# A change to a kernel

A Trainium2 kernel in Tile for eight cores. Each change is traced through the code before it is run; then its result is given, and at the end why.

## The inputs

From the reference program:

~~~python
D_MODEL = 1024
BATCH = 1
SEQ = 128
DEPTH = 1
DEC_BATCH = 1
DEC_SEQ = 1024
PAST_LEN = 256
GRID_W = 64
N_HEADS_A = 4
HEAD_K = 128
HEAD_V = 128
D_A = N_HEADS_A * HEAD_V
CONV_K = 5
CHUNK = 64
N_GROUPS_B = 4
POOL_WINDOWS = (2, 4, 8, 16)
D_B = 512
GROUP_B = D_B // N_GROUPS_B
D_FF = 2816
N_MOD = 6
EPS = 1e-6
D_IN = 4 * D_A + 4 * N_HEADS_A + D_B + 2 * D_MODEL
kernel_name = "hybrid_deltanet_pool_diffusion_step"
_drawn_inputs = setup_float32
def setup_float32(seed: int = 0) -> dict:
    key = jax.random.key(0)
    ks = jax.random.split(key, 24)
    f32 = jnp.float32
    def nrm(k, shape, scale):
        return jax.random.normal(k, shape, f32) * scale
    dt = jnp.exp(jax.random.uniform(ks[14], (DEPTH, 2, N_HEADS_A), f32, math.log(1e-3), math.log(1e-1)))
    return {
        'x_prompt': nrm(ks[0], (BATCH, SEQ, D_MODEL), 1.0),
        'x_sample': nrm(ks[1], (DEC_BATCH, DEC_SEQ, D_MODEL), 1.0),
        'state_delta': nrm(ks[2], (DEC_BATCH, DEPTH, 2, N_HEADS_A, HEAD_K, HEAD_V), HEAD_K ** -0.5),
        'c': nrm(ks[3], (DEC_BATCH, D_MODEL), 1.0),
        'c_ctx': nrm(ks[4], (D_MODEL,), 1.0),
        'w_mod': nrm(ks[5], (DEPTH, D_MODEL, N_MOD * D_MODEL), 0.5 * D_MODEL ** -0.5),
        'b_mod': nrm(ks[6], (DEPTH, N_MOD * D_MODEL), 0.01),
        'g_pre_mix': 1.0 + nrm(ks[7], (DEPTH, D_MODEL), 0.02),
        'g_post_mix': 1.0 + nrm(ks[8], (DEPTH, D_MODEL), 0.02),
        'g_pre_ffn': 1.0 + nrm(ks[9], (DEPTH, D_MODEL), 0.02),
        'g_post_ffn': 1.0 + nrm(ks[10], (DEPTH, D_MODEL), 0.02),
        'w_in': nrm(ks[11], (DEPTH, D_MODEL, D_IN), D_MODEL ** -0.5),
        'conv_w': nrm(ks[12], (DEPTH, CONV_K, 3 * D_A), CONV_K ** -0.5),
        'a_log': jnp.log(jax.random.uniform(ks[13], (DEPTH, 2, N_HEADS_A), f32, 1.0, 16.0)),
        'dt_bias': dt + jnp.log(-jnp.expm1(-dt)),
        'g_onorm': 1.0 + nrm(ks[15], (DEPTH, HEAD_V), 0.02),
        'w_a_proj': nrm(ks[16], (DEPTH, D_A, D_MODEL), D_A ** -0.5),
        'w_pool': nrm(ks[17], (DEPTH, N_GROUPS_B, GROUP_B, GROUP_B), GROUP_B ** -0.5),
        'pool_scale': 1.0 + nrm(ks[18], (DEPTH, D_B), 0.02),
        'w_b_proj': nrm(ks[19], (DEPTH, D_B, D_MODEL), D_B ** -0.5),
        'w_o': nrm(ks[20], (DEPTH, D_MODEL, D_MODEL), D_MODEL ** -0.5),
        'w_up': nrm(ks[21], (DEPTH, D_MODEL, 2 * D_FF), D_MODEL ** -0.5),
        'w_down': nrm(ks[22], (DEPTH, D_FF, D_MODEL), D_FF ** -0.5),
    }
def setup_float32(seed=0):
    import zlib
    import numpy as np
    out = dict(_drawn_inputs(seed))
    spreads = {}
    factors = {'state_delta': 5.954,
     'b_mod': 2.935,
     'g_post_mix': 8.0,
     'g_pre_ffn': 22.248,
     'g_post_ffn': 32.565,
     'g_onorm': 37.376,
     'pool_scale': 25.844}
    for name, (base, spread) in spreads.items():
        noise = np.random.default_rng([zlib.crc32(name.encode()), seed]).standard_normal(out[name].shape)
        drawn = base * np.exp(spread * noise) if base else spread * noise
        out[name] = __import__('jax').numpy.asarray(drawn.astype(out[name].dtype))
    for name, factor in factors.items():
        out[name] = (out[name] * factor).astype(out[name].dtype)
    return out
def setup_inputs():
    return {k: jnp.asarray(v).astype(jnp.bfloat16) for k, v in setup_float32(0).items()}
~~~

## The kernel

This version passes the check below. Parts that the changes do not touch are left out, as marked.

~~~python
import math
from contextlib import ExitStack
import numpy as np
import ml_dtypes
from concourse import mybir, bass
AF = mybir.ActivationFunctionType
ALU = mybir.AluOpType
AX = mybir.AxisListType
BF = mybir.dt.bfloat16
F32 = mybir.dt.float32
GROUPS = [list(range(8))]
EPS = 1e-6
NB = 10
INFLIGHT = 3
WINDOWS = (2, 4, 8, 16)
GRID = 64
LEVELS = (2, 4, 8, 16, 32, 64)
def input_shard_spec():
    tok = ("core_a", "core_b", "hbm")
    return {
        "x_prompt": (None, tok, None),
        "x_sample": (None, tok, None),
        "a_log": (None, "hbm", ("core_a", "core_b")),
        "dt_bias": (None, "hbm", ("core_a", "core_b")),
        "state_delta": (None, None, "hbm", ("core_a", "core_b"), None, None),
    }
def _dir_tables():
    i = np.arange(128)
    tabs = []
    for d in range(2):
        before = (lambda a, b: a < b) if d == 0 else (lambda a, b: a > b)
        a, b = i[:, None], i[None, :]
        eye = (a == b).astype(np.float32)
        uinc = (before(a, b) | (a == b)).astype(np.float32)
        su = before(b, a).astype(np.float32)
        neg = np.where(before(a, b) | (a == b), 0.0, -30000.0)
        def off(s):
            same = (a // (2 * s)) == (b // (2 * s))
            return (same & before(b // s, a // s)).astype(np.float32)
        t = [eye, np.ones((128, 128)), uinc, su, neg, (eye - off(1)).T]
        t += [eye - off(s) for s in LEVELS]
        tabs.append(np.stack(t, 1))
    return np.stack(tabs, 0).astype(ml_dtypes.bfloat16)
def _window(n, w):
    t = np.arange(n)
    lo = np.clip(t - w // 2, 0, n)
    hi = np.clip(t + (w - w // 2), 0, n)
    return lo, hi
def _pool_tables():
    rows = 1024 // GRID
    tab = np.zeros((4, 128, 10, 128), np.float32)
    inv = np.zeros((4, 128, 9), np.float32)
    for gi, w in enumerate(WINDOWS):
        lo, hi = _window(GRID, w)
        s = np.arange(GRID)
        acol = ((s[:, None] >= lo[None, :]) & (s[:, None] < hi[None, :])).astype(np.float32)
        rlo, rhi = _window(rows, w)
        for k in range(9):
            delta = k - 4
            for hi_ in range(2):
                for ho in range(2):
                    off = (2 * delta + hi_) - ho
                    if -(w // 2) <= off < w - w // 2:
                        tab[gi, hi_ * 64:hi_ * 64 + 64, k, ho * 64:ho * 64 + 64] = acol
        cnt = ((rhi - rlo)[:, None] * (hi - lo)[None, :]).reshape(8, 128)
        inv[gi, :, :8] = (1.0 / cnt).T
        plo, phi = _window(128, w)
        s = np.arange(128)
        tab[gi, :, 9, :] = ((s[:, None] >= plo[None, :]) & (s[:, None] < phi[None, :]))
        inv[gi, :, 8] = 1.0 / (phi - plo)
    return tab.astype(ml_dtypes.bfloat16), inv
SHARE = [("qin0", "mox"), ("qin1", "foG"), ("qin2", "moG"), ("diag", "fox"), ("qs0", "NTs"), ("qs1", "Bs"),
         ("qs2", "Sall"), ("xsn", "ysn"), ("xpn", "ypn"), ("mosq", "sq1", "fosq"), ("DT", "mg"), ("din", "ro"),
         ("dsend", "x1A")] + [("zz", "ya")] + [(f"y{c}", f"UW{c}") for c in range(9)] + \
        [(f"LQ{c}", f"prod{c}") for c in range(9)] + [(f"hT{c}", f"h2T{c}") for c in range(8)]
def kernel(tc, ins, outs):
    nc = tc.nc
    V, A, G, PE, SP = nc.vector, nc.scalar, nc.gpsimd, nc.tensor, nc.sync
    pid = nc.partition_id()
# ... lines 80 to 86 left out
    with ExitStack() as es:
        wp = es.enter_context(tc.sbuf_pool(name="wp", bufs=NB))
        sb = es.enter_context(tc.sbuf_pool(name="sb", bufs=1))
# ... lines 90 to 92 left out
        def T(shape, dt, name):
            return sb.tile(shape, dt, name=name, tag=share.get(name, name))
        def R(shape, dt, name):
            return rot.tile(shape, dt, name=name, tag=name)
        def PS(shape, dt=F32):
            return pd_.tile(shape, dt, name="ps", tag="ps")
        def PF(shape, dt=F32):
            return pf_.tile(shape, dt, name="pf", tag="pf")
        stream = []
        def bulk(out, in_):
            i = SP.dma_start(out=out, in_=in_)
            if len(stream) >= INFLIGHT:
                tc.add_manual_dep(i.ins, stream[-INFLIGHT].ins.name,
                                  mybir.DependencyInfo(mybir.DependencyClass.Sync, mybir.DependencyReason.DATA),
                                  reason="bounded weight stream")
            stream.append(i)
        def W(src, shape):
            t = wp.tile([128, 4096], BF, name="w", tag="w")
            n = int(np.prod(shape[1:]))
            v = t[:shape[0], :n]
            if len(shape) == 4:
                v = v.rearrange("p (a b c) -> p a b c", a=shape[1], b=shape[2])
                for q in range(shape[2]):
                    bulk(v[:, :, q, :], src[q])
                return v
            v = v.rearrange("p (a b) -> p a b", a=shape[1])
            half = max(1, shape[1] // 2)
            if n <= 2048:
                bulk(v, src)
            else:
                bulk(v[:, 0:half, :], src[:, 0:half, :])
                bulk(v[:, half:, :], src[:, half:, :])
            return v
        def exchange(items, mode, pats):
            with tc.collective(replica_groups=GROUPS, shared_outs=[t[2] for t in items], sems=len(items)) as cc:
                incs = []
                for (dst, src, _), sem, pat in zip(items, cc.sems, pats):
                    incs.append(cc.remote_dma_broadcast_einops(dst, src, remote_sem=sem, **{mode: pat}))
                for (dst, src, whole), sem, inc in zip(items, cc.sems, incs):
                    cc.wait_inc(sem, inc, acquire=[whole])
        xs = T([128, 1024], BF, "xs")
        xp = T([16, 1024], BF, "xp")
        SP.dma_start(out=xs[:], in_=ins["x_sample"][0])
        SP.dma_start(out=xp[:], in_=ins["x_prompt"][0])
        cT = T([128, 2, 8], BF, "cT")
        SP.dma_start(out=cT[:, 0, :], in_=ins["c_ctx"][:].rearrange("(p t) -> p t", p=128))
        SP.dma_start(out=cT[:, 1, :], in_=ins["c"][0].rearrange("(p t) -> p t", p=128))
        dtab_d = nc.inline_tensor(_dir_tables(), name="dtab")
        idt = T([128, 128], BF, "idt")
        SP.dma_start(out=idt[:], in_=dtab_d[0, :, 0, :])
        ident = idt[:]
        wmod = ins["w_mod"][0].rearrange("(p t) c -> p t c", p=128)
        def load_mod(j):
            return W(wmod[:, :, bass.ds(pid * 256 + j * 2048, 256)], [128, 8, 256])
        w_m0 = load_mod(0)
        vec = T([80, 128], BF, "vec")
        vec2 = T([20, 128], BF, "vec2")
        SP.dma_start(out=vec[0:48, :], in_=ins["b_mod"][0].rearrange("(a b) -> a b", b=128))
        for k, nm in enumerate(("g_pre_mix", "g_post_mix", "g_pre_ffn", "g_post_ffn")):
            SP.dma_start(out=vec[48 + 8 * k:56 + 8 * k, :], in_=ins[nm][0].rearrange("(a b) -> a b", b=128))
        w_in = ins["w_in"][0].rearrange("(t p) c -> p t c", p=128)
        w_ab = T([128, 8, 16], BF, "w_ab")
        SP.dma_start(out=w_ab[:], in_=w_in[:, :, 2048:2064])
        w_qkv = [W(w_in[:, :, 512 * k:512 * k + 512], [128, 8, 512]) for k in range(3)]
        SP.dma_start(out=vec2[0:4, :], in_=ins["pool_scale"][0].rearrange("(a b) -> a b", b=128))
        SP.dma_start(out=vec2[4:5, :], in_=ins["g_onorm"][:, :])
        for part in range(3):
            SP.dma_start(out=vec2[5 + 5 * part:10 + 5 * part, :],
                         in_=ins["conv_w"][0][:, bass.ds(h * 128 + part * 512, 128)])
        aldt = T([128, 2], BF, "aldt")
        SP.dma_start(out=aldt[:, 0:1], in_=ins["a_log"][0].partition_broadcast(128).rearrange("p a b -> p (a b)"))
        SP.dma_start(out=aldt[:, 1:2], in_=ins["dt_bias"][0].partition_broadcast(128).rearrange("p a b -> p (a b)"))
        tab = T([128, 12, 128], BF, "tab")
        bulk(tab[:], dtab_d[bass.ds(d, 1)].rearrange("o p t f -> p (o t) f"))
        _, ones, uinc, su, neg, n1t = (tab[:, k, :] for k in range(6))
        w_u = W(w_in[:, :, 2064:2576], [128, 8, 512])
        ptab_np, inv_np = _pool_tables()
        ptab_d = nc.inline_tensor(ptab_np, name="ptab")
        inv_d = nc.inline_tensor(inv_np, name="pinv")
        ptab = T([128, 10, 128], BF, "ptab")
        pinv = T([128, 9], F32, "pinv")
        bulk(ptab[:], ptab_d[bass.ds(h, 1)].rearrange("o p t f -> p (o t) f"))
        SP.dma_start(out=pinv[:], in_=inv_d[bass.ds(h, 1)].rearrange("o p t -> p (o t)"))
        w_m1 = load_mod(1)
        w_m2 = load_mod(2)
        s0 = T([128, 128], BF, "s0")
        SP.dma_start(out=s0[:], in_=ins["state_delta"][0, 0, 0, 0])
        w_pool = T([64, 8, 128], BF, "w_pool")
        bulk(w_pool[:], ins["w_pool"][0].rearrange("g (f c) e -> c (g f) e", c=64))
        w_z = W(w_in[:, :, 1536:2048], [128, 8, 512])
        w_g = [W(w_in[:, :, 2576 + 512 * k:2576 + 512 * k + 512], [128, 8, 512]) for k in range(4)]
        w_b = W(ins["w_b_proj"][0].rearrange("(t p) c -> p t c", p=128), [128, 4, 1024])
        w_a = W(ins["w_a_proj"][0].rearrange("(t p) c -> p t c", p=128), [128, 4, 1024])
        w_o = [W(ins["w_o"][0].rearrange("(t p) c -> p t c", p=128)[:, 4 * k:4 * k + 4, :], [128, 4, 1024]) for k in range(2)]
        wu = ins["w_up"][0].rearrange("(t p) c -> p t c", p=128)
        wd = ins["w_down"][0].rearrange("(t p) c -> p t c", p=128)
        epst = T([128, 1], F32, "epst")
        V.memset(epst[:], EPS)
        mhalf = T([128, 2], F32, "mhalf")
# ... lines 192 to 201 left out
        def mod_piece(j, w):
            pm = PF([128, 2, 2])
            for t2 in range(2):
                for t in range(8):
                    PE.matmul(pm[:, t2, :], w[:, t, t2 * 128:t2 * 128 + 128], sil[:, t, :], start=(t == 0), stop=(t == 7))
            mine = T([128, 4], F32, f"mmine{j}")
            V.tensor_copy(mine[:], pm[:].rearrange("p a b -> p (a b)"))
            every = T([128, 8, 4], F32, f"mevery{j}")
            exchange([(every[:], mine[:], every[:])], "repeat", ["R p f -> S p R f"])
            sl = modT[:, 16 * j:16 * j + 16, :]
            V.tensor_tensor(sl, every[:].rearrange("p r (t c) -> p (r t) c", c=2),
                            vT[:, 16 * j:16 * j + 16].unsqueeze(2).to_broadcast([128, 16, 2]), ALU.add)
        def fold(name, mod0, g0, plus_one):
            t = T([128, 8, 2], F32, name)
            V.scalar_tensor_tensor(t[:], modT[:, mod0:mod0 + 8, :], 1.0 if plus_one else 0.0,
                                   vT[:, g0:g0 + 8].unsqueeze(2).to_broadcast([128, 8, 2]), ALU.add, ALU.mult)
            return t
        def seg(c):
            return slice(0, 16) if c == 0 else slice(16, 144)
        pv = PF([128, 80], BF)
# ... lines 222 to 227 left out
        xsn = T([128, 1024], BF, "xsn")
        xpn = T([16, 1024], BF, "xpn")
# ... lines 230 to 236 left out
        hT = [T([128, 144], BF, f"hT{k}") for k in range(8)]
# ... lines 238 to 256 left out
                      pab[:, 0, :].rearrange("p (k d h) -> p h d k", k=2, d=2))
        V.tensor_copy(ab_p[:].rearrange("p (h d) k -> p h d k", d=2),
                      pab[0:16, 1, :].rearrange("p (k d h) -> p h d k", k=2, d=2))
        abinp = T([128, 2], F32, "abinp")
        abins = T([128, 8, 2], F32, "abins")
        exchange([(abins[:], ab_s[:], abins[:]), (abinp[:], ab_p[:], abinp[:])], "rearrange",
                 ["R p S f -> S p R f", "R p S f -> S (R p) f"])
        qin = [T([128, 1028], BF, f"qin{k}") for k in range(3)]
        qinp = [T([128, 132], BF, f"qinp{k}") for k in range(3)]
        for part in range(3):
            for t_, n in ((qin[part], 1028), (qinp[part], 132)):
                G.memset(t_[:, 0:2], 0.0)
                G.memset(t_[:, n - 2:n], 0.0)
        for part in range(3):
            qs = T([128, 8, 128], BF, f"qs{part}")
            qp = T([128, 8, 16], BF, f"qp{part}")
            for hh in range(2):
                pq = PS([128, 2, 144])
                for k in range(2):
                    c0 = (2 * hh + k) * 128
                    for t in range(8):
                        PE.matmul(pq[:, k, :], w_qkv[part][:, t, c0:c0 + 128], hT[t][:], start=(t == 0), stop=(t == 7))
                o1 = qs[:, 4 * hh:4 * hh + 4, :].rearrange("p (h d) f -> p h d f", d=2)
                o2 = qp[:, 4 * hh:4 * hh + 4, :].rearrange("p (h d) f -> p h d f", d=2)
                i1 = pq[:, :, 16:144].unsqueeze(2).to_broadcast([128, 2, 2, 128])
                i2 = pq[:, :, 0:16].unsqueeze(2).to_broadcast([128, 2, 2, 16])
                if hh == 0:
                    A.copy(o1, i1)
                    A.copy(o2, i2)
                else:
                    V.tensor_copy(o1, i1)
                    V.tensor_copy(o2, i2)
            exchange([(qin[part][:, 2:1026].rearrange("p (r f) -> p r f", r=8), qs[:], qin[part][:]),
                      (qinp[part][:, 2:130].rearrange("p (r f) -> p r f", r=8), qp[:], qinp[part][:])], "rearrange",
                     ["R p S f -> S p R f"] * 2)
        pv2 = PF([128, 20], BF)
        PE.transpose(pv2[:], vec2[:], ident[0:20, 0:20])
        V.tensor_copy(vT[:, 80:100], pv2[:])
        aldf = T([128, 2], F32, "aldf")
        V.tensor_copy(aldf[:], aldt[:])
        nexp = T([128, 1], F32, "nexp")
        A.activation(nexp[:], aldf[:, 0:1], AF.Exp)
        V.tensor_scalar(nexp[:], nexp[:], -1.0, None, ALU.mult)
        X = T([128, 2, 9], F32, "X")
# ... lines 301 to 308 left out
        sp = T([128, 2, 9], F32, "sp")
# ... lines 310 to 313 left out
        V.tensor_copy(gf[:], gb[:])
        pg = PS([128, 3, 9])
        PE.matmul(pg[:, 0, :], uinc, gb[:], start=True, stop=True)
        PE.matmul(pg[:, 1, :], su, gb[:], start=True, stop=True)
        PE.matmul(pg[:, 2, :], ones, gb[:], start=True, stop=True)
        E = T([128, 5, 9], F32, "E")
        V.tensor_scalar(E[:, 2, :], sp[:, 1, :], -0.5, None, ALU.mult)
        V.tensor_scalar(E[:, 1, :], pg[:, 0, :], -0.5 * math.log(128.0), None, ALU.add)
        V.tensor_tensor(E[:, 3, :], pg[:, 0, :], E[:, 2, :], ALU.add)
        V.tensor_tensor(E[:, 4, :], pg[:, 1, :], E[:, 2, :], ALU.add)
        V.tensor_copy(E[:, 0, :], pg[:, 2, :])
        M6 = T([128, 6, 9], F32, "M6")
        A.activation(M6[:, 0:5, :], E[:], AF.Exp)
        V.memset(M6[:, 5, :], 128.0 ** -0.5)
        DT = T([128, 9, 128], BF, "DT")
        for g in range(3):
            pd = PS([128, 3, 128])
# ... lines 331 to 336 left out
        diag = T([128, 15, 128], BF, "diag")
        for k in range(15):
            if k % 3 == 2:
                G.tensor_scalar(diag[:, k, :], ident, vT[:, 85 + k:86 + k], None, ALU.mult)
            else:
                V.tensor_scalar(diag[:, k, :], ident, vT[:, 85 + k:86 + k], None, ALU.mult)
        ILT = [T([128, 3, 128], BF, f"ILT{g}") for g in range(3)]
        LQs, VK, QD = [], [], []
        for c in range(9):
            g, k = c // 3, c % 3
            pc = PS([128, 384])
            src, off = (qin, 128 * c) if c < 8 else (qinp, 0)
            for part in range(3):
                for j in range(5):
                    PE.matmul(pc[:, 128 * part:128 * part + 128], src[part][:, off + j:off + j + 128],
                              diag[:, 5 * part + j, :], start=(j == 0), stop=(j == 4))
            y = T([128, 384], BF, f"y{c}")
            last_silu = A.activation(y[:], pc[:], AF.Silu)
            ssq = T([128, 2], F32, f"ssq{c}")
            jk = R([128, 128], BF, "jk")
            A.activation(jk[:], y[:, 0:128], AF.Square, accum_out=ssq[:, 0:1])
            jk = R([128, 128], BF, "jk")
            A.activation(jk[:], y[:, 128:256], AF.Square, accum_out=ssq[:, 1:2])
            rr = T([128, 2], F32, f"rr{c}")
            V.tensor_scalar(rr[:], ssq[:], EPS, None, ALU.add)
            G.tensor_tensor(rr[:], rr[:], mhalf[:], ALU.pow)
            sc = T([128, 5], F32, f"sc{c}")
            V.tensor_scalar(sc[:, 2:5], M6[:, 2:5, c], rr[:, 1:2], None, ALU.mult)
            V.tensor_scalar(sc[:, 0:1], M6[:, 5:6, c], rr[:, 0:1], None, ALU.mult)
            V.tensor_scalar(sc[:, 1:2], M6[:, 1:2, c], rr[:, 0:1], None, ALU.mult)
            kq = R([128, 2, 128], BF, f"kq{k}")
            V.tensor_scalar(kq[:, 0, :], y[:, 128:256], sc[:, 2:3], None, ALU.mult)
            V.tensor_scalar(kq[:, 1, :], y[:, 0:128], sc[:, 0:1], None, ALU.mult)
            LQ = T([128, 2, 128], BF, f"LQ{c}")
            LQs.append(LQ)
            vk = T([128, 2, 128], BF, f"vk{c}")
            VK.append(vk)
            qd = T([128, 128], BF, f"qd{c}")
            QD.append(qd)
            pk = PS([128, 2, 128], BF)
            PE.transpose(pk[:, 0, :], kq[:, 0, :], ident)
            PE.transpose(pk[:, 1, :], kq[:, 1, :], ident)
            kqT = R([128, 2, 128], BF, f"kqT{k}")
            V.tensor_copy(kqT[:], pk[:])
            pG = PS([128, 2, 128])
            PE.matmul(pG[:], kqT[:, 0, :], kqT[:], start=True, stop=True)
            V.tensor_tensor(ILT[g][:, k, :], pG[:, 0, :], DT[:, c, :], ALU.mult)
            V.tensor_tensor(LQ[:, 0, :], pG[:, 1, :], DT[:, c, :], ALU.mult)
            G.tensor_scalar(vk[:, 0, :], y[:, 256:384], M6[:, 2, c:c + 1], None, ALU.mult)
            V.tensor_scalar(vk[:, 1, :], y[:, 128:256], sc[:, 3:4], -1.0, ALU.mult, ALU.mult)
            A.mul(LQ[:, 1, :], y[:, 128:256], sc[:, 4:5])
            A.mul(qd[:], y[:, 0:128], sc[:, 1:2])
        TT, TM = [None] * 3, [None] * 3
        for g in range(3):
            G.affine_select(out=ILT[g][:], in_=ILT[g][:], pattern=[[0, 3], [1, 128]], compare_op=ALU.not_equal,
# ... lines 392 to 421 left out
        NTs = T([128, 8, 128], BF, "NTs")
        Bs = T([128, 8, 128], BF, "Bs")
        UWs, QeTs = [None] * 9, [None] * 9
        order = [0, 7, 1, 6, 2, 5, 3, 4, 8]
        for c in order:
# ... lines 427 to 429 left out
            UW = T([128, 2, 128], BF, f"UW{c}")
# ... lines 431 to 433 left out
        for c in order:
            UW = UWs[c]
# ... lines 436 to 440 left out
            slot = d * (7 - 2 * c) + c
            PE.matmul(pB[:, 1, :], UW[:, 1, :], LQs[c][:, 1, :], start=True, stop=True)
            V.tensor_copy(Bs[:, bass.ds(slot, 1), :].rearrange("p o f -> p (o f)"), pB[:, 0, :])
            V.scalar_tensor_tensor(NTs[:, bass.ds(slot, 1), :].rearrange("p o f -> p (o f)"), ident,
                                   M6[:, 0, c:c + 1], pB[:, 1, :], ALU.mult, ALU.add)
            pQ = PS([128, 128])
            PE.matmul(pQ[:], UW[:, 1, :], LQs[c][:, 0, :], start=True, stop=False)
            PE.matmul(pQ[:], QD[c][:], ident, start=False, stop=True)
            QeT = T([128, 128], BF, f"QeT{c}")
            A.copy(QeT[:], pQ[:])
            QeTs[c] = QeT
        Sall = T([128, 8, 128], BF, "Sall")
        S = s0
        for p in range(8):
            G.tensor_copy(Sall[:, bass.ds(d * (7 - 2 * p) + p, 1), :].rearrange("p o f -> p (o f)"), S[:])
            if p < 7:
# ... lines 457 to 459 left out
                S = T([128, 128], BF, f"S{p}")
# ... lines 461 to 481 left out
        for t in range(8):
            PE.matmul(pu2[:], hT[t][:, 0:16], w_u[:, t, :], start=(t == 0), stop=(t == 7))
        up_ = T([16, 8, 64], BF, "up_")
        A.copy(up_[:].rearrange("p s c -> p (s c)"), pu2[:])
        uin = T([128, 8, 64], BF, "uin")
        uinp = T([128, 64], BF, "uinp")
        exchange([(uin[:], us[:], uin[:]), (uinp[:], up_[:], uinp[:])], "rearrange",
                 ["R p S f -> S p R f", "R p S f -> S (R p) f"])
        mod_piece(1, w_m1)
        mod_piece(2, w_m2)
        G1 = fold("G1", 16, 56, False)
        A2 = fold("A2", 32, 64, True)
# ... lines 494 to 508 left out
        for t in range(8):
            PE.transpose(pdt[:, t, :], dn[:, t, :], ident)
        V.tensor_copy(dsend[:, :, 16:144], pdt[:])
        pdt2 = PF([64, 128], BF)
        PE.transpose(pdt2[:], dn[:, 8, :], ident)
        V.tensor_copy(dsend[:, :, 0:16], pdt2[:].rearrange("p (r f) -> p r f", r=8))
        din = T([64, 8, 144], BF, "din")
        exchange([(din[:], dsend[:], din[:])], "rearrange", ["R p S f -> S p R f"])
        sall = T([128, 8, 128], BF, "sall")
        exchange([(sall[:], st[:], sall[:])], "repeat", ["R p f -> S p R f"])
        oin = T([128, 8, 144], BF, "oin")
        exchange([(oin[:], osend[:], oin[:])], "rearrange", ["R p S f -> S p R f"])
        zz = T([128, 4, 144], BF, "zz")
        sg = T([128, 16, 144], BF, "sg")
        for m in range(10):
            pz = PF([128, 2, 144])
# ... lines 525 to 565 left out
        ro = T([128, 4, 144], F32, "ro")
# ... lines 567 to 578 left out
        mg = T([128, 8, 144], BF, "mg")
        for m in range(4):
# ... lines 581 to 587 left out
            V.tensor_tensor(mg[:, 2 * m:2 * m + 2, :], tmp[:], tb[:, 2 * m:2 * m + 2, :], ALU.add)
        def rms(sq, name):
            pr = PS([128, 144])
            for t in range(8):
                PE.matmul(pr[:], ones, sq[:, t, :], start=(t == 0), stop=(t == 7))
            r32 = T([128, 144], F32, name + "r32")
            r = T([128, 144], BF, name + "r")
            A.activation(r32[:], pr[:], AF.Sqrt, scale=1.0 / 1024, bias=epst[:])
            V.reciprocal(r32[:], r32[:])
            V.tensor_copy(r[:], r32[:])
            return r
        def out_proj(nk, lhs, rhs, Gv, res, name):
            yG = T([128, 8, 144], BF, name + "G")
            sq = T([128, 8, 144], BF, name + "sq")
# ... lines 602 to 620 left out
        sq1 = T([128, 8, 144], BF, "sq1")
# ... lines 622 to 650 left out
        ysn = T([128, 1024], BF, "ysn")
        ypn = T([16, 1024], BF, "ypn")
# ... lines 653 to 659 left out
        ya_h = [wp.tile([128, 8, 512], BF, name="yall", tag="w") for _ in range(2)]
        yp_h = [wp.tile([16, 8, 512], BF, name="ypall", tag="w") for _ in range(2)]
        for dd in range(2):
            SP.dma_start(out=new_state[0, 0, dd].rearrange("h k v -> k h v"),
                         in_=sall[:].rearrange("p (h d) f -> p h d f", d=2)[:, :, dd, :])
        exchange([(ya_h[0][:], ysn[:, 0:512], ya_h[0][:]), (ya_h[1][:], ysn[:, 512:1024], ya_h[1][:]),
                  (yp_h[0][:], ypn[:, 0:512], yp_h[0][:]), (yp_h[1][:], ypn[:, 512:1024], yp_h[1][:])], "repeat", ["R p f -> S p R f"] * 4)
        for k in range(2):
            SP.dma_start(out=y_sample[0].rearrange("(r p) f -> p r f", r=8)[:, :, 512 * k:512 * k + 512], in_=ya_h[k][:])
            SP.dma_start(out=y_prompt[0].rearrange("(r p) f -> p r f", r=8)[:, :, 512 * k:512 * k + 512], in_=yp_h[k][:])
~~~

## The check

Each version is built for the chip and then run in the instruction-level simulator with its race detector on. The run must end, and the outputs must be finite and agree with the reference within bounds. A version can fail by a data race, a semaphore race, a deadlock, NaN or inf, wrong values, a read of memory that it has not written, or a refusal by the build. The simulator fills memory that was never written with NaN and refuses most reads of bytes that still belong to an earlier tile. Tile gives a tile its slot at its first write; tiles of one tag take their slots in the order in which the code first writes them, while other ready work may be reordered; a deadlock over slots is found when the kernel is built. The race detector takes semaphore waits and drains, with what follows from them, as order. Queue order serves between TensorE's matmuls and transposes, except in the row-tile case below; on another engine it does not order a compute instruction's write after an earlier compute instruction's read, whatever the distance. It also counts as data races, when nothing orders them, two engines on one PSUM bank and 32-partition quadrant, reads included; two matmuls from different row tiles of one tiling mode into one bank and quadrant; and two Pool instructions in which different Q7 cores both read or both write the same 16 partitions, the cores being counted from each operand's start partition. A wait on an engine's compute instruction covers its earlier compute instructions. Most reads of SBUF or PSUM bytes last written under another tensor's name are refused, padding included.

## Change 1, to the kernel above

~~~diff
--- before.py
+++ after.py
@@ -10,8 +10,8 @@
 F32 = mybir.dt.float32
 GROUPS = [list(range(8))]
 EPS = 1e-6
-NB = 10
-INFLIGHT = 3
+NB = 9
+INFLIGHT = 4
 WINDOWS = (2, 4, 8, 16)
 GRID = 64
 LEVELS = (2, 4, 8, 16, 32, 64)
@@ -69,8 +69,8 @@
         tab[gi, :, 9, :] = ((s[:, None] >= plo[None, :]) & (s[:, None] < phi[None, :]))
         inv[gi, :, 8] = 1.0 / (phi - plo)
     return tab.astype(ml_dtypes.bfloat16), inv
-SHARE = [("qin0", "mox"), ("qin1", "foG"), ("qin2", "moG"), ("diag", "fox"), ("qs0", "NTs"), ("qs1", "Bs"),
-         ("qs2", "Sall"), ("xsn", "ysn"), ("xpn", "ypn"), ("mosq", "sq1", "fosq"), ("DT", "mg"), ("din", "ro"),
+SHARE = [("mox", "fox"), ("diag", "foG", "moG"), ("qs0", "NTs"), ("qs1", "Bs"),
+         ("qs2", "Sall"), ("xsn", "ysn"), ("xpn", "ypn"), ("mosq", "sq1", "fosq"), ("DT", "mg"),
          ("dsend", "x1A")] + [("zz", "ya")] + [(f"y{c}", f"UW{c}") for c in range(9)] + \
         [(f"LQ{c}", f"prod{c}") for c in range(9)] + [(f"hT{c}", f"h2T{c}") for c in range(8)]
 def kernel(tc, ins, outs):
@@ -99,12 +99,16 @@
         def PF(shape, dt=F32):
             return pf_.tile(shape, dt, name="pf", tag="pf")
         stream = []
+        hold = []
+        def after(i, other, why):
+            tc.add_manual_dep(i.ins, other.ins.name,
+                              mybir.DependencyInfo(mybir.DependencyClass.Sync, mybir.DependencyReason.DATA), reason=why)
         def bulk(out, in_):
             i = SP.dma_start(out=out, in_=in_)
             if len(stream) >= INFLIGHT:
-                tc.add_manual_dep(i.ins, stream[-INFLIGHT].ins.name,
-                                  mybir.DependencyInfo(mybir.DependencyClass.Sync, mybir.DependencyReason.DATA),
-                                  reason="bounded weight stream")
+                after(i, stream[-INFLIGHT], "bounded weight stream")
+            while hold:
+                after(i, hold.pop(), "weights yield to an exchange")
             stream.append(i)
         def W(src, shape):
             t = wp.tile([128, 4096], BF, name="w", tag="w")
@@ -112,80 +116,75 @@
             v = t[:shape[0], :n]
             if len(shape) == 4:
                 v = v.rearrange("p (a b c) -> p a b c", a=shape[1], b=shape[2])
-                for q in range(shape[2]):
-                    bulk(v[:, :, q, :], src[q])
+                for k in range(0, 8, 4):
+                    for q in range(shape[2]):
+                        bulk(v[:, k:k + 4, q, :], src[q][:, k:k + 4, :])
                 return v
             v = v.rearrange("p (a b) -> p a b", a=shape[1])
-            half = max(1, shape[1] // 2)
-            if n <= 2048:
-                bulk(v, src)
-            else:
-                bulk(v[:, 0:half, :], src[:, 0:half, :])
-                bulk(v[:, half:, :], src[:, half:, :])
+            step = max(1, 1024 // shape[2])
+            for k in range(0, shape[1], step):
+                bulk(v[:, k:k + step, :], src[:, k:k + step, :])
             return v
+        mev = [T([128, 8, 4], F32, f"mevery{j}") for j in range(3)]
+        abinp = T([128, 2], F32, "abinp")
+        abins = T([128, 8, 2], F32, "abins")
+        qin = [T([128, 1028], BF, f"qin{k}") for k in range(3)]
+        qinp = [T([128, 132], BF, f"qinp{k}") for k in range(3)]
+        uin = T([128, 8, 64], BF, "uin")
+        uinp = T([128, 64], BF, "uinp")
+        din = T([64, 8, 144], BF, "din")
+        sall = T([128, 8, 128], BF, "sall")
+        oin = T([128, 8, 144], BF, "oin")
+        for part in range(3):
+            for t_, n in ((qin[part], 1028), (qinp[part], 132)):
+                G.memset(t_[:, 0:2], 0.0)
+                G.memset(t_[:, n - 2:n], 0.0)
+        landing = [t_[:] for t_ in mev + [abins, abinp] + qin + qinp + [uin, uinp, din, sall, oin]]
+        coll = ExitStack()
+        cc = coll.enter_context(tc.collective(replica_groups=GROUPS, shared_outs=landing, sems=11))
+        free_sems = list(cc.sems)
         def exchange(items, mode, pats):
-            with tc.collective(replica_groups=GROUPS, shared_outs=[t[2] for t in items], sems=len(items)) as cc:
-                incs = []
-                for (dst, src, _), sem, pat in zip(items, cc.sems, pats):
-                    incs.append(cc.remote_dma_broadcast_einops(dst, src, remote_sem=sem, **{mode: pat}))
-                for (dst, src, whole), sem, inc in zip(items, cc.sems, incs):
-                    cc.wait_inc(sem, inc, acquire=[whole])
+            sem = free_sems.pop(0)
+            total = 0
+            for (dst, src, _), pat in zip(items, pats):
+                total += cc.remote_dma_broadcast_einops(dst, src, remote_sem=sem, **{mode: pat})
+            cc.wait_inc(sem, total, acquire=[t[2] for t in items])
         xs = T([128, 1024], BF, "xs")
         xp = T([16, 1024], BF, "xp")
+        cT = T([128, 2, 8], BF, "cT")
+        A.dma_start(out=cT[:, 0, :], in_=ins["c_ctx"][:].rearrange("(p t) -> p t", p=128))
+        A.dma_start(out=cT[:, 1, :], in_=ins["c"][0].rearrange("(p t) -> p t", p=128))
+        wmod = ins["w_mod"][0].rearrange("(p t) c -> p t c", p=128)
+        def load_mod(j):
+            return W(wmod[:, :, bass.ds(pid * 256 + j * 2048, 256)], [128, 8, 256])
+        w_m0 = load_mod(0)
         SP.dma_start(out=xs[:], in_=ins["x_sample"][0])
         SP.dma_start(out=xp[:], in_=ins["x_prompt"][0])
-        cT = T([128, 2, 8], BF, "cT")
-        SP.dma_start(out=cT[:, 0, :], in_=ins["c_ctx"][:].rearrange("(p t) -> p t", p=128))
-        SP.dma_start(out=cT[:, 1, :], in_=ins["c"][0].rearrange("(p t) -> p t", p=128))
         dtab_d = nc.inline_tensor(_dir_tables(), name="dtab")
         idt = T([128, 128], BF, "idt")
         SP.dma_start(out=idt[:], in_=dtab_d[0, :, 0, :])
         ident = idt[:]
-        wmod = ins["w_mod"][0].rearrange("(p t) c -> p t c", p=128)
-        def load_mod(j):
-            return W(wmod[:, :, bass.ds(pid * 256 + j * 2048, 256)], [128, 8, 256])
-        w_m0 = load_mod(0)
         vec = T([80, 128], BF, "vec")
         vec2 = T([20, 128], BF, "vec2")
-        SP.dma_start(out=vec[0:48, :], in_=ins["b_mod"][0].rearrange("(a b) -> a b", b=128))
+        A.dma_start(out=vec[0:48, :], in_=ins["b_mod"][0].rearrange("(a b) -> a b", b=128))
         for k, nm in enumerate(("g_pre_mix", "g_post_mix", "g_pre_ffn", "g_post_ffn")):
-            SP.dma_start(out=vec[48 + 8 * k:56 + 8 * k, :], in_=ins[nm][0].rearrange("(a b) -> a b", b=128))
+            A.dma_start(out=vec[48 + 8 * k:56 + 8 * k, :], in_=ins[nm][0].rearrange("(a b) -> a b", b=128))
         w_in = ins["w_in"][0].rearrange("(t p) c -> p t c", p=128)
         w_ab = T([128, 8, 16], BF, "w_ab")
         SP.dma_start(out=w_ab[:], in_=w_in[:, :, 2048:2064])
         w_qkv = [W(w_in[:, :, 512 * k:512 * k + 512], [128, 8, 512]) for k in range(3)]
-        SP.dma_start(out=vec2[0:4, :], in_=ins["pool_scale"][0].rearrange("(a b) -> a b", b=128))
-        SP.dma_start(out=vec2[4:5, :], in_=ins["g_onorm"][:, :])
+        tab = T([128, 12, 128], BF, "tab")
+        bulk(tab[:], dtab_d[bass.ds(d, 1)].rearrange("o p t f -> p (o t) f"))
+        _, ones, uinc, su, neg, n1t = (tab[:, k, :] for k in range(6))
+        aldt = T([128, 2], BF, "aldt")
         for part in range(3):
             SP.dma_start(out=vec2[5 + 5 * part:10 + 5 * part, :],
                          in_=ins["conv_w"][0][:, bass.ds(h * 128 + part * 512, 128)])
-        aldt = T([128, 2], BF, "aldt")
+        SP.dma_start(out=vec2[0:4, :], in_=ins["pool_scale"][0].rearrange("(a b) -> a b", b=128))
+        SP.dma_start(out=vec2[4:5, :], in_=ins["g_onorm"][:, :])
         SP.dma_start(out=aldt[:, 0:1], in_=ins["a_log"][0].partition_broadcast(128).rearrange("p a b -> p (a b)"))
         SP.dma_start(out=aldt[:, 1:2], in_=ins["dt_bias"][0].partition_broadcast(128).rearrange("p a b -> p (a b)"))
-        tab = T([128, 12, 128], BF, "tab")
-        bulk(tab[:], dtab_d[bass.ds(d, 1)].rearrange("o p t f -> p (o t) f"))
-        _, ones, uinc, su, neg, n1t = (tab[:, k, :] for k in range(6))
         w_u = W(w_in[:, :, 2064:2576], [128, 8, 512])
-        ptab_np, inv_np = _pool_tables()
-        ptab_d = nc.inline_tensor(ptab_np, name="ptab")
-        inv_d = nc.inline_tensor(inv_np, name="pinv")
-        ptab = T([128, 10, 128], BF, "ptab")
-        pinv = T([128, 9], F32, "pinv")
-        bulk(ptab[:], ptab_d[bass.ds(h, 1)].rearrange("o p t f -> p (o t) f"))
-        SP.dma_start(out=pinv[:], in_=inv_d[bass.ds(h, 1)].rearrange("o p t -> p (o t)"))
-        w_m1 = load_mod(1)
-        w_m2 = load_mod(2)
-        s0 = T([128, 128], BF, "s0")
-        SP.dma_start(out=s0[:], in_=ins["state_delta"][0, 0, 0, 0])
-        w_pool = T([64, 8, 128], BF, "w_pool")
-        bulk(w_pool[:], ins["w_pool"][0].rearrange("g (f c) e -> c (g f) e", c=64))
-        w_z = W(w_in[:, :, 1536:2048], [128, 8, 512])
-        w_g = [W(w_in[:, :, 2576 + 512 * k:2576 + 512 * k + 512], [128, 8, 512]) for k in range(4)]
-        w_b = W(ins["w_b_proj"][0].rearrange("(t p) c -> p t c", p=128), [128, 4, 1024])
-        w_a = W(ins["w_a_proj"][0].rearrange("(t p) c -> p t c", p=128), [128, 4, 1024])
-        w_o = [W(ins["w_o"][0].rearrange("(t p) c -> p t c", p=128)[:, 4 * k:4 * k + 4, :], [128, 4, 1024]) for k in range(2)]
-        wu = ins["w_up"][0].rearrange("(t p) c -> p t c", p=128)
-        wd = ins["w_down"][0].rearrange("(t p) c -> p t c", p=128)
         epst = T([128, 1], F32, "epst")
         V.memset(epst[:], EPS)
         mhalf = T([128, 2], F32, "mhalf")
@@ -206,7 +205,7 @@
                     PE.matmul(pm[:, t2, :], w[:, t, t2 * 128:t2 * 128 + 128], sil[:, t, :], start=(t == 0), stop=(t == 7))
             mine = T([128, 4], F32, f"mmine{j}")
             V.tensor_copy(mine[:], pm[:].rearrange("p a b -> p (a b)"))
-            every = T([128, 8, 4], F32, f"mevery{j}")
+            every = mev[j]
             exchange([(every[:], mine[:], every[:])], "repeat", ["R p f -> S p R f"])
             sl = modT[:, 16 * j:16 * j + 16, :]
             V.tensor_tensor(sl, every[:].rearrange("p r (t c) -> p (r t) c", c=2),
@@ -257,16 +256,8 @@
                       pab[:, 0, :].rearrange("p (k d h) -> p h d k", k=2, d=2))
         V.tensor_copy(ab_p[:].rearrange("p (h d) k -> p h d k", d=2),
                       pab[0:16, 1, :].rearrange("p (k d h) -> p h d k", k=2, d=2))
-        abinp = T([128, 2], F32, "abinp")
-        abins = T([128, 8, 2], F32, "abins")
         exchange([(abins[:], ab_s[:], abins[:]), (abinp[:], ab_p[:], abinp[:])], "rearrange",
                  ["R p S f -> S p R f", "R p S f -> S (R p) f"])
-        qin = [T([128, 1028], BF, f"qin{k}") for k in range(3)]
-        qinp = [T([128, 132], BF, f"qinp{k}") for k in range(3)]
-        for part in range(3):
-            for t_, n in ((qin[part], 1028), (qinp[part], 132)):
-                G.memset(t_[:, 0:2], 0.0)
-                G.memset(t_[:, n - 2:n], 0.0)
         for part in range(3):
             qs = T([128, 8, 128], BF, f"qs{part}")
             qp = T([128, 8, 16], BF, f"qp{part}")
@@ -275,7 +266,7 @@
                 for k in range(2):
                     c0 = (2 * hh + k) * 128
                     for t in range(8):
-                        PE.matmul(pq[:, k, :], w_qkv[part][:, t, c0:c0 + 128], hT[t][:], start=(t == 0), stop=(t == 7))
+                        v_mm = PE.matmul(pq[:, k, :], w_qkv[part][:, t, c0:c0 + 128], hT[t][:], start=(t == 0), stop=(t == 7))
                 o1 = qs[:, 4 * hh:4 * hh + 4, :].rearrange("p (h d) f -> p h d f", d=2)
                 o2 = qp[:, 4 * hh:4 * hh + 4, :].rearrange("p (h d) f -> p h d f", d=2)
                 i1 = pq[:, :, 16:144].unsqueeze(2).to_broadcast([128, 2, 2, 128])
@@ -284,13 +275,35 @@
                     A.copy(o1, i1)
                     A.copy(o2, i2)
                 else:
-                    V.tensor_copy(o1, i1)
                     V.tensor_copy(o2, i2)
+                    v_sent = V.tensor_copy(o1, i1)
             exchange([(qin[part][:, 2:1026].rearrange("p (r f) -> p r f", r=8), qs[:], qin[part][:]),
                       (qinp[part][:, 2:130].rearrange("p (r f) -> p r f", r=8), qp[:], qinp[part][:])], "rearrange",
                      ["R p S f -> S p R f"] * 2)
+        ptab_np, inv_np = _pool_tables()
+        ptab_d = nc.inline_tensor(ptab_np, name="ptab")
+        inv_d = nc.inline_tensor(inv_np, name="pinv")
+        ptab = T([128, 10, 128], BF, "ptab")
+        pinv = T([128, 9], F32, "pinv")
+        hold.append(v_sent)
+        bulk(ptab[:], ptab_d[bass.ds(h, 1)].rearrange("o p t f -> p (o t) f"))
+        SP.dma_start(out=pinv[:], in_=inv_d[bass.ds(h, 1)].rearrange("o p t -> p (o t)"))
+        w_z = W(w_in[:, :, 1536:2048], [128, 8, 512])
+        w_m1 = load_mod(1)
+        w_m2 = load_mod(2)
+        s0 = T([128, 128], BF, "s0")
+        SP.dma_start(out=s0[:], in_=ins["state_delta"][0, 0, 0, 0])
+        w_pool = T([64, 8, 128], BF, "w_pool")
+        bulk(w_pool[:], ins["w_pool"][0].rearrange("g (f c) e -> c (g f) e", c=64))
+        w_g = [W(w_in[:, :, 2576 + 512 * k:2576 + 512 * k + 512], [128, 8, 512]) for k in range(4)]
+        w_b = W(ins["w_b_proj"][0].rearrange("(t p) c -> p t c", p=128), [128, 4, 1024])
+        w_a = W(ins["w_a_proj"][0].rearrange("(t p) c -> p t c", p=128), [128, 4, 1024])
+        w_o = [W(ins["w_o"][0].rearrange("(t p) c -> p t c", p=128)[:, 4 * k:4 * k + 4, :], [128, 4, 1024]) for k in range(2)]
+        wu = ins["w_up"][0].rearrange("(t p) c -> p t c", p=128)
+        wd = ins["w_down"][0].rearrange("(t p) c -> p t c", p=128)
         pv2 = PF([128, 20], BF)
-        PE.transpose(pv2[:], vec2[:], ident[0:20, 0:20])
+        with tc.issue_after(v_mm.ins):
+            PE.transpose(pv2[:], vec2[:], ident[0:20, 0:20])
         V.tensor_copy(vT[:, 80:100], pv2[:])
         aldf = T([128, 2], F32, "aldf")
         V.tensor_copy(aldf[:], aldt[:])
@@ -317,14 +330,14 @@
         PE.matmul(pg[:, 1, :], su, gb[:], start=True, stop=True)
         PE.matmul(pg[:, 2, :], ones, gb[:], start=True, stop=True)
         E = T([128, 5, 9], F32, "E")
-        V.tensor_scalar(E[:, 2, :], sp[:, 1, :], -0.5, None, ALU.mult)
-        V.tensor_scalar(E[:, 1, :], pg[:, 0, :], -0.5 * math.log(128.0), None, ALU.add)
-        V.tensor_tensor(E[:, 3, :], pg[:, 0, :], E[:, 2, :], ALU.add)
-        V.tensor_tensor(E[:, 4, :], pg[:, 1, :], E[:, 2, :], ALU.add)
-        V.tensor_copy(E[:, 0, :], pg[:, 2, :])
+        V.tensor_scalar(E[:, 1, :], sp[:, 1, :], -0.5, None, ALU.mult)
+        V.tensor_scalar(E[:, 0, :], pg[:, 0, :], -0.5 * math.log(128.0), None, ALU.add)
+        V.tensor_tensor(E[:, 2, :], pg[:, 0, :], E[:, 1, :], ALU.add)
+        V.tensor_tensor(E[:, 3, :], pg[:, 1, :], E[:, 1, :], ALU.add)
+        V.tensor_copy(E[:, 4, :], pg[:, 2, :])
         M6 = T([128, 6, 9], F32, "M6")
-        A.activation(M6[:, 0:5, :], E[:], AF.Exp)
-        V.memset(M6[:, 5, :], 128.0 ** -0.5)
+        V.memset(M6[:, 0, :], 128.0 ** -0.5)
+        A.activation(M6[:, 1:6, :], E[:], AF.Exp)
         DT = T([128, 9, 128], BF, "DT")
         for g in range(3):
             pd = PS([128, 3, 128])
@@ -341,9 +354,9 @@
             else:
                 V.tensor_scalar(diag[:, k, :], ident, vT[:, 85 + k:86 + k], None, ALU.mult)
         ILT = [T([128, 3, 128], BF, f"ILT{g}") for g in range(3)]
-        LQs, VK, QD = [], [], []
-        for c in range(9):
-            g, k = c // 3, c % 3
+        LQs, VK, QD = [None] * 9, [None] * 9, [None] * 9
+        YS, SC, KQT = [None] * 9, [None] * 9, [None] * 9
+        def conv_chunk(c):
             pc = PS([128, 384])
             src, off = (qin, 128 * c) if c < 8 else (qinp, 0)
             for part in range(3):
@@ -351,41 +364,50 @@
                     PE.matmul(pc[:, 128 * part:128 * part + 128], src[part][:, off + j:off + j + 128],
                               diag[:, 5 * part + j, :], start=(j == 0), stop=(j == 4))
             y = T([128, 384], BF, f"y{c}")
-            last_silu = A.activation(y[:], pc[:], AF.Silu)
+            last = A.activation(y[:], pc[:], AF.Silu)
             ssq = T([128, 2], F32, f"ssq{c}")
-            jk = R([128, 128], BF, "jk")
-            A.activation(jk[:], y[:, 0:128], AF.Square, accum_out=ssq[:, 0:1])
-            jk = R([128, 128], BF, "jk")
-            A.activation(jk[:], y[:, 128:256], AF.Square, accum_out=ssq[:, 1:2])
+            for k in range(2):
+                jk = R([128, 128], BF, "jk")
+                A.activation(jk[:], y[:, 128 * k:128 * k + 128], AF.Square, accum_out=ssq[:, k:k + 1])
             rr = T([128, 2], F32, f"rr{c}")
             V.tensor_scalar(rr[:], ssq[:], EPS, None, ALU.add)
             G.tensor_tensor(rr[:], rr[:], mhalf[:], ALU.pow)
+            YS[c], SC[c] = y, rr
+            return last
+        def scale_chunk(c):
+            y, rr = YS[c], SC[c]
             sc = T([128, 5], F32, f"sc{c}")
             V.tensor_scalar(sc[:, 2:5], M6[:, 2:5, c], rr[:, 1:2], None, ALU.mult)
-            V.tensor_scalar(sc[:, 0:1], M6[:, 5:6, c], rr[:, 0:1], None, ALU.mult)
-            V.tensor_scalar(sc[:, 1:2], M6[:, 1:2, c], rr[:, 0:1], None, ALU.mult)
-            kq = R([128, 2, 128], BF, f"kq{k}")
+            V.tensor_scalar(sc[:, 0:2], M6[:, 0:2, c], rr[:, 0:1], None, ALU.mult)
+            kq = R([128, 2, 128], BF, f"kq{c % 3}")
             V.tensor_scalar(kq[:, 0, :], y[:, 128:256], sc[:, 2:3], None, ALU.mult)
             V.tensor_scalar(kq[:, 1, :], y[:, 0:128], sc[:, 0:1], None, ALU.mult)
-            LQ = T([128, 2, 128], BF, f"LQ{c}")
-            LQs.append(LQ)
-            vk = T([128, 2, 128], BF, f"vk{c}")
-            VK.append(vk)
-            qd = T([128, 128], BF, f"qd{c}")
-            QD.append(qd)
             pk = PS([128, 2, 128], BF)
             PE.transpose(pk[:, 0, :], kq[:, 0, :], ident)
             PE.transpose(pk[:, 1, :], kq[:, 1, :], ident)
-            kqT = R([128, 2, 128], BF, f"kqT{k}")
+            kqT = R([128, 2, 128], BF, f"kqT{c % 3}")
             V.tensor_copy(kqT[:], pk[:])
+            KQT[c] = kqT
+            LQs[c] = T([128, 2, 128], BF, f"LQ{c}")
+            VK[c] = T([128, 2, 128], BF, f"vk{c}")
+            QD[c] = T([128, 128], BF, f"qd{c}")
+            G.tensor_scalar(VK[c][:, 0, :], y[:, 256:384], M6[:, 2, c:c + 1], None, ALU.mult)
+            V.tensor_scalar(VK[c][:, 1, :], y[:, 128:256], sc[:, 3:4], -1.0, ALU.mult, ALU.mult)
+            A.mul(LQs[c][:, 1, :], y[:, 128:256], sc[:, 4:5])
+            A.mul(QD[c][:], y[:, 0:128], sc[:, 1:2])
+        def gram_chunk(c):
+            g, k = c // 3, c % 3
             pG = PS([128, 2, 128])
-            PE.matmul(pG[:], kqT[:, 0, :], kqT[:], start=True, stop=True)
+            PE.matmul(pG[:], KQT[c][:, 0, :], KQT[c][:], start=True, stop=True)
             V.tensor_tensor(ILT[g][:, k, :], pG[:, 0, :], DT[:, c, :], ALU.mult)
-            V.tensor_tensor(LQ[:, 0, :], pG[:, 1, :], DT[:, c, :], ALU.mult)
-            G.tensor_scalar(vk[:, 0, :], y[:, 256:384], M6[:, 2, c:c + 1], None, ALU.mult)
-            V.tensor_scalar(vk[:, 1, :], y[:, 128:256], sc[:, 3:4], -1.0, ALU.mult, ALU.mult)
-            A.mul(LQ[:, 1, :], y[:, 128:256], sc[:, 4:5])
-            A.mul(qd[:], y[:, 0:128], sc[:, 1:2])
+            V.tensor_tensor(LQs[c][:, 0, :], pG[:, 1, :], DT[:, c, :], ALU.mult)
+        for c in range(13):
+            if c < 9:
+                last_silu = conv_chunk(c)
+            if 3 <= c < 12:
+                scale_chunk(c - 3)
+            if 4 <= c:
+                gram_chunk(c - 4)
         TT, TM = [None] * 3, [None] * 3
         for g in range(3):
             G.affine_select(out=ILT[g][:], in_=ILT[g][:], pattern=[[0, 3], [1, 128]], compare_op=ALU.not_equal,
@@ -442,7 +464,7 @@
             PE.matmul(pB[:, 1, :], UW[:, 1, :], LQs[c][:, 1, :], start=True, stop=True)
             V.tensor_copy(Bs[:, bass.ds(slot, 1), :].rearrange("p o f -> p (o f)"), pB[:, 0, :])
             V.scalar_tensor_tensor(NTs[:, bass.ds(slot, 1), :].rearrange("p o f -> p (o f)"), ident,
-                                   M6[:, 0, c:c + 1], pB[:, 1, :], ALU.mult, ALU.add)
+                                   M6[:, 5, c:c + 1], pB[:, 1, :], ALU.mult, ALU.add)
             pQ = PS([128, 128])
             PE.matmul(pQ[:], UW[:, 1, :], LQs[c][:, 0, :], start=True, stop=False)
             PE.matmul(pQ[:], QD[c][:], ident, start=False, stop=True)
@@ -483,8 +505,6 @@
             PE.matmul(pu2[:], hT[t][:, 0:16], w_u[:, t, :], start=(t == 0), stop=(t == 7))
         up_ = T([16, 8, 64], BF, "up_")
         A.copy(up_[:].rearrange("p s c -> p (s c)"), pu2[:])
-        uin = T([128, 8, 64], BF, "uin")
-        uinp = T([128, 64], BF, "uinp")
         exchange([(uin[:], us[:], uin[:]), (uinp[:], up_[:], uinp[:])], "rearrange",
                  ["R p S f -> S p R f", "R p S f -> S (R p) f"])
         mod_piece(1, w_m1)
@@ -512,12 +532,10 @@
         pdt2 = PF([64, 128], BF)
         PE.transpose(pdt2[:], dn[:, 8, :], ident)
         V.tensor_copy(dsend[:, :, 0:16], pdt2[:].rearrange("p (r f) -> p r f", r=8))
-        din = T([64, 8, 144], BF, "din")
         exchange([(din[:], dsend[:], din[:])], "rearrange", ["R p S f -> S p R f"])
-        sall = T([128, 8, 128], BF, "sall")
         exchange([(sall[:], st[:], sall[:])], "repeat", ["R p f -> S p R f"])
-        oin = T([128, 8, 144], BF, "oin")
         exchange([(oin[:], osend[:], oin[:])], "rearrange", ["R p S f -> S p R f"])
+        coll.close()
         zz = T([128, 4, 144], BF, "zz")
         sg = T([128, 16, 144], BF, "sg")
         for m in range(10):
@@ -662,8 +680,13 @@
         for dd in range(2):
             SP.dma_start(out=new_state[0, 0, dd].rearrange("h k v -> k h v"),
                          in_=sall[:].rearrange("p (h d) f -> p h d f", d=2)[:, :, dd, :])
-        exchange([(ya_h[0][:], ysn[:, 0:512], ya_h[0][:]), (ya_h[1][:], ysn[:, 512:1024], ya_h[1][:]),
-                  (yp_h[0][:], ypn[:, 0:512], yp_h[0][:]), (yp_h[1][:], ypn[:, 512:1024], yp_h[1][:])], "repeat", ["R p f -> S p R f"] * 4)
+        with tc.collective(replica_groups=GROUPS, shared_outs=[t_[:] for t_ in ya_h + yp_h], sems=4) as c2:
+            incs = []
+            for k, (dst, src) in enumerate(((ya_h[0], ysn[:, 0:512]), (yp_h[0], ypn[:, 0:512]),
+                                            (ya_h[1], ysn[:, 512:1024]), (yp_h[1], ypn[:, 512:1024]))):
+                incs.append(c2.remote_dma_broadcast_einops(dst[:], src, remote_sem=c2.sems[k], repeat="R p f -> S p R f"))
+            for k, dst in enumerate((ya_h[0], yp_h[0], ya_h[1], yp_h[1])):
+                c2.wait_inc(c2.sems[k], incs[k], acquire=[dst[:]])
         for k in range(2):
             SP.dma_start(out=y_sample[0].rearrange("(r p) f -> p r f", r=8)[:, :, 512 * k:512 * k + 512], in_=ya_h[k][:])
             SP.dma_start(out=y_prompt[0].rearrange("(r p) f -> p r f", r=8)[:, :, 512 * k:512 * k + 512], in_=yp_h[k][:])
~~~

### Trace

1. The hunks, in order.
 - Constants: `NB` 10 to 9, `INFLIGHT` 3 to 4.
 - `SHARE`: the `qin*` and `din`/`ro` pairings go; `("mox", "fox")` and `("diag", "foG", "moG")` come.
 - `bulk`/`after`/`hold`: extra Sync edges.
 - `W`: smaller pieces.
 - Landing tiles `mev`, `abinp`, `abins`, `qin`, `qinp`, `uin`, `uinp`, `din`, `sall`, `oin` are created first. One collective has `sems=11`, with one semaphore per `exchange`.
 - Loads are reordered; some move to the ACT queue.
 - `mod_piece` uses `mev[j]`; later `T` calls for landing tiles go.
 - `v_mm`, `v_sent` and `tc.issue_after` are added; late weights move behind `v_sent`.
 - `E`/`M6` rows are permuted.
 - The chunk loop becomes three staggered functions.
 - `coll.close()` follows the `oin` exchange; the last exchange gets its own collective `c2`.

2. Semaphores. Does `free_sems.pop(0)` run dry? The calls are three `mod_piece`, one for `abins`/`abinp`, three for `part`, one for `uin`/`uinp`, and one each for `din`, `sall`, `oin`: 3+1+3+1+3 = 11. The list is exactly used up.

3. Two transfers now raise one semaphore. Can the wait be met by only one of them? `total +=` adds both returned increments and `cc.wait_inc(sem, total, acquire=...)` waits for the sum. The skill page on DMA warns that an intermediate count on a shared semaphore does not tell which bytes have landed; here no intermediate count is waited for, and the two destinations are acquired together. For `part` 0 that is `qin[0]` and `qinp[0]`, for the last exchange `oin` alone. No second wait of `exchange` uses the same semaphore.

4. Landing bytes. Is anything read that nothing wrote? `qin` columns 0:2 and 1026:1028 and `qinp` 0:2 and 130:132 are cleared by `G.memset` ahead of the collective; the middle 1024 and 128 columns come from the transfers. Chunk 7 reads `off + j` up to 896+4+128 = 1028, within the tile. `landing` lists 3+2+3+3+5 = 16 tiles, every acquired one among them. Each landing tile is filled once, so a peer's early send cannot meet an older use of it. Their tags are no longer paired in `SHARE`: `qin`, `din` and the rest own their slots from the start.

5. Space. Dropping one `w` buffer frees 4096 x 2 = 8192 bytes per partition. Unpairing `din` and `ro` adds 2304. The `mox`/`fox` tag is new, and its shape lies in left-out lines of `out_proj`; were it 8 x 144 at two bytes it would be 2304. `qin*` shrinks if anything. Growth stays below 8192.

6. `W` pieces. For shape [128,8,512], `step` is 2: pieces 0:2 to 6:8. For [128,8,256] it is 4: two pieces. For [128,4,1024] it is 1: four pieces. `w_pool` and `tab` call `bulk` directly. The four-axis branch covers `k` = 0 and 4 and fills eight rows; its callers are left out, but `wu` has 1024/128 = 8 row tiles.

7. Can the weight stream deadlock with nine slots? First writes run `w_m0`, three `w_qkv`, `w_u` (5), then `w_z`, `w_m1`, `w_m2`, `w_g[0]` (9). `w_g[1]` waits for `w_m0`, `w_g[2]` and `w_g[3]` for `w_qkv[0]` and `[1]`, `w_b` for `w_qkv[2]`, `w_a` for `w_u`, `w_o[0]` for `w_m1`, `w_o[1]` for `w_m2`. The consumers of `w_z` need `w_z`, `hT` and the exchanges; all four `w_g` loads precede `w_o[0]` on SP. No consumer waits on a load behind the one it releases. `INFLIGHT` edges point only backwards.

8. The `hold` edge. `hold.append(v_sent)` makes the `ptab` load wait for the last `V.tensor_copy(o1, i1)` of part 2. That copy needs `w_qkv[2]`, loaded earlier, and `hT`, which needs `w_m0`, `vec` and `xs`, all issued before. `hold` is emptied by the `while`. `v_mm` is the last `w_qkv` matmul, and `vec2` is loaded ahead of the blocked load. No cycle appears.

9. Names moved later. `ptab`, `pinv`, `s0`, `w_pool`, `w_z` and the rest are now defined after the `qin` exchanges; printed uses come later (`S = s0`, `mod_piece(1, w_m1)`). `cT` and part of `vec` load through ACT, a legal HWDGE issuer in the skill page on DMA.

10. `M6` rows. Old: 0 total decay, 1 `pg0` less log, 2 to 4 the half terms, 5 constant. New: `E[:, 0..4]` land in `M6[:, 1:6]`, so row 1 is `pg0` less log, row 2 the `sp` half, row 3 `pg0` plus half, row 4 `pg1` plus half, row 5 the total; row 0 is the memset. `sc[:, 0:2]` takes rows 0 and 1 times `rr[:, 0:1]`, equal to the two old lines. `NTs` now takes row 5. `E[:, 1, :]` is written before rows 2 and 3 read it. Values agree with the old ones.

11. Staggered chunks. Trip 0: `conv_chunk(0)`. Trip 3: conv 3, scale 0. Trip 4: conv 4, scale 1, gram 0. Trip 8: conv 8, scale 5, gram 4. Trip 11: scale 8, gram 7. Trip 12: gram 8. Each gram reads the `KQT` of the trip before. Tag `kqT0` is retaken by scale 3 in trip 6, after gram 0 in trip 4, so even one buffer suffices. `YS`, `SC`, `LQs`, `VK`, `QD` are filled before use. Each `pc`, `pk`, `pG` is read by one engine, so no bank is shared by two readers. Pool reads only SBUF: `y`, `M6`, `rr`, `mhalf`.

12. The new tag pairs. `diag` dies after conv 8; `moG` follows, then `foG`. Could `fox` be first written while `mox` still serves as `res`? With one buffer that would be a cycle for the build to find. The lines of `out_proj` that create and read these tiles are left out, as is its call, so the printed code does not show which tile carries the residual. This stays open.

13. Final exchange. `c2` takes four semaphores and four transfers, each with its own wait on `c2.sems[k]`, in matching order of `incs` and destinations. `sall`, read by the `new_state` stores, was acquired long before. `coll.close()` comes after the eleventh wait, so no wait remains outside.

14. Weighing. Semaphore counts, landing bytes, slot order, row permutation and staggering all close. The riskiest new access is the read of `qin`/`qinp` while the long collective is still open, and `cc.wait_inc(sem, total, acquire=[t[2] for t in items])` closes it. The remaining doubt is `mox` against `fox`, a slot deadlock if the residual lives there, which no printed line shows. A pass is forecast.

Verdict before the run: it passes the check (chance of passing: 66 in 100).

### Result

The version deadlocked.

~~~text
concourse.bass_interp.DeadlockException: Deadlock detected!
Tile fox_2919 (needed by I-2921, InstTensorTensor from kernel.py::636) is waiting for a slot of tag 'sh_mox' of pool 'sb' (bufs=1); all of that tag's slots are held by mox_2112.
If the tiles on a line above must be live at the same time, raise bufs= for their tag or give some of them another tag.
Core 0, ins I-2928, InstMatmult from kernel.py::674 deadlocked waiting for instruction I-2921, InstTensorTensor from kernel.py::636 to complete in instruction I-2928
Core 0, ins I-2929, InstMatmult from kernel.py::675 deadlocked waiting for instruction I-2921, InstTensorTensor from kernel.py::636 to complete in instruction I-2929
Core 0, ins I-2929, InstMatmult from kernel.py::675 deadlocked waiting for instruction I-2928, InstMatmult from kernel.py::674 to start in instruction I-2929
Core 0, ins I-2930, InstMatmult from kernel.py::674 deadlocked waiting for instruction I-2921, InstTensorTensor from kernel.py::636 to complete in instruction I-2930
Core 0, ins I-2930, InstMatmult from kernel.py::674 deadlocked waiting for instruction I-2928, InstMatmult from kernel.py::674 to start in instruction I-2930
Core 0, ins I-2931, InstMatmult from kernel.py::675 deadlocked waiting for instruction I-2921, InstTensorTensor from kernel.py::636 to complete in instruction I-2931
Core 0, ins I-2931, InstMatmult from kernel.py::675 deadlocked waiting for instruction I-2929, InstMatmult from kernel.py::675 to start in instruction I-2931
Core 0, ins I-2931, InstMatmult from kernel.py::675 deadlocked waiting for instruction I-2928, InstMatmult from kernel.py::674 to start in instruction I-2931
Core 0, ins I-2932, InstMatmult from kernel.py::674 deadlocked waiting for instruction I
~~~

## Trying a fix

Step 12 found this slot cycle: the `InstTensorTensor` I-2921 must write `fox_2919`, yet `mox_2112` holds the one slot of `sh_mox`, likely as the residual it reads. `("mox", "fox")` goes; the dead `diag` takes `fox` back, and `moG` pairs with `foG`.

~~~diff
--- before.py
+++ after.py
@@ -70,5 +70,5 @@
         inv[gi, :, 8] = 1.0 / (phi - plo)
     return tab.astype(ml_dtypes.bfloat16), inv
-SHARE = [("mox", "fox"), ("diag", "foG", "moG"), ("qs0", "NTs"), ("qs1", "Bs"),
+SHARE = [("diag", "fox"), ("moG", "foG"), ("qs0", "NTs"), ("qs1", "Bs"),
          ("qs2", "Sall"), ("xsn", "ysn"), ("xpn", "ypn"), ("mosq", "sq1", "fosq"), ("DT", "mg"),
          ("dsend", "x1A")] + [("zz", "ya")] + [(f"y{c}", f"UW{c}") for c in range(9)] + \
~~~

`mox` then owns its slot, so `fox` waits only for `diag`, dead since the convolutions; `foG` waits for `moG`, likely dead once `mox` exists. The patch adds one slot: 2304 bytes if `moG` and `foG` hold 8 x 144 two-byte values. With 2304 for `din`/`ro`, and `qin*` now separate, growth stays below the 8192 freed. A race that the deadlock hid remains the main risk; a pass is likelier. Chance of passing: 82 in 100.

The patched version passed the check.

The run confirms that `mox` and `fox` need separate slots, and that `foG` may take the slot of `moG`; the patched version was not run on a chip. It cures the fault and changes nothing but these pairings. What it gives up is one slot of space, and `fox`, `moG` and `foG` leave the tags that the change chose. The try says that step 12 found the slot cycle; step 12 only asked about it and left it open. Leaving `fox` out of `SHARE` would also separate the two. That `mox` is the residual, and when `moG` dies, were guesses at left-out lines.

## Why change 1 failed

Tile gives a tile its slot at its first write and frees it after the last of its accesses. The first is stated by the check, the second is how Tile releases a tile. With one slot for two tiles, no access to the earlier may be ordered at or behind the first write of the later. Before the change, the pairs `("qin0", "mox")` and `("diag", "fox")` kept the two tiles in different slots.

On a chip. The build stops while the instructions are being ordered, so no program exists and nothing reaches a chip.

The trace in hindsight. Step 12 reached the right pair and asked the right question: "Could `fox` be first written while `mox` still serves as `res`?". It left the question open, and step 14 then forecast a pass.

Printed lines lean towards the fault. `def out_proj(nk, lhs, rhs, Gv, res, name)` has a residual argument and builds names as `name + "G"`; the prefixes `mo` and `fo` give `moG` and `foG`, and the names `mox` and `fox` fit two calls of the same helper. The second residual is naturally the first result. The old `SHARE` kept `mox` and `fox` on separate tags, a further hint that they overlap. The calls, and so the residual passed to each, are not printed, so this was strongly suggested, not proved.

Step 5 treated the new tag only as a matter of bytes. Step 12 also says that `moG` and `foG` follow `diag`; the printed lines do not show when those two die. The patched version lets `moG` and `foG` share one slot and passed, which bears out that pair, while `fox` follows `diag` again. The run named no second fault.

Two smaller slips did not affect the result. Step 9 says that part of `vec` loads through ACT, but the change moves all five `vec` loads to `A.dma_start`; it is `vec2` that stays on SP. Step 3 says that `cc.wait_inc` waits for the sum; by default it only declares the count, and it is the later accesses of the tiles in `acquire=` that wait for it, so the conclusion of that step stands.

To carry over. When a change gives two tiles of a `bufs=1` pool one tag with one slot, find the last access to the earlier and the first write of the later; if that first write itself reads the earlier tile, as a residual chain suggests, or if an access to the earlier tile has to wait for that write, the build deadlocks.
